# A change to a kernel

A Trainium2 kernel in raw Bass. Each change is traced through the code before it is run; then its result is given, and at the end why.

## The inputs

From the reference program:

~~~python
D_MODEL = 1024
BATCH = 1
SEQ = 512
DEPTH = 2
DEC_BATCH = 8
DEC_SEQ = 16
PAST_LEN = 1024
CHUNK = 64
Q_BLOCK = 128
N_A_LAYERS = max(1, DEPTH // 2)
N_B_LAYERS = DEPTH - N_A_LAYERS
DH_A = 64
H_A = D_MODEL // (2 * DH_A)
DV_A = 2 * DH_A
H_B = 16
DH_B = D_MODEL // H_B
D_FF = ((8 * D_MODEL + 3 * 256 - 1) // (3 * 256)) * 256
ROPE_THETA = 10000.0
EPS = 1e-6
kernel_name = 'yoco_diffattn_stickbreaking_stream_step'
_drawn_inputs = setup_inputs
def setup_inputs(seed: int = 0) -> dict:
    key = jax.random.key(seed)
    ks = jax.random.split(key, 20)
    def nrm(k, shape, scale=1.0):
        return jax.random.normal(k, shape, jnp.float32) * scale
    qkv_cols = 2 * H_A * 2 * DH_A + H_A * DV_A
    return {
        'x_prompt': nrm(ks[0], (BATCH, SEQ, D_MODEL)),
        'x_sample': nrm(ks[1], (DEC_BATCH, DEC_SEQ, D_MODEL)),
        'cache_k_a': nrm(ks[2], (N_A_LAYERS, DEC_BATCH, PAST_LEN, H_A, 2, DH_A)),
        'cache_v_a': nrm(ks[3], (N_A_LAYERS, DEC_BATCH, PAST_LEN, H_A, DV_A)),
        'cache_k_s': nrm(ks[4], (DEC_BATCH, PAST_LEN, H_B, DH_B)),
        'cache_v_s': nrm(ks[5], (DEC_BATCH, PAST_LEN, H_B, DH_B)),
        'norm_mix_g': 1.0 + nrm(ks[6], (DEPTH, D_MODEL), 0.02),
        'norm_ffn_g': 1.0 + nrm(ks[7], (DEPTH, D_MODEL), 0.02),
        'w_qkv_a': nrm(ks[8], (N_A_LAYERS, D_MODEL, qkv_cols), D_MODEL ** -0.5),
        'q_norm_g_a': 1.0 + nrm(ks[9], (N_A_LAYERS, DH_A), 0.02),
        'k_norm_g_a': 1.0 + nrm(ks[10], (N_A_LAYERS, DH_A), 0.02),
        'lambda_a': nrm(ks[11], (N_A_LAYERS, 4, DH_A), 0.1),
        'subln_g_a': 1.0 + nrm(ks[12], (N_A_LAYERS, DV_A), 0.02),
        'w_o_a': nrm(ks[13], (N_A_LAYERS, H_A * DV_A, D_MODEL), (H_A * DV_A) ** -0.5),
        'kv_norm_g': 1.0 + nrm(ks[14], (D_MODEL,), 0.02),
        'w_kv_s': nrm(ks[15], (D_MODEL, 2 * H_B * DH_B), D_MODEL ** -0.5),
        'w_q_b': nrm(ks[16], (N_B_LAYERS, D_MODEL, H_B * DH_B), D_MODEL ** -0.5),
        'w_o_b': nrm(ks[17], (N_B_LAYERS, H_B * DH_B, D_MODEL), (H_B * DH_B) ** -0.5),
        'w_gate_up': nrm(ks[18], (DEPTH, D_MODEL, 2 * D_FF), D_MODEL ** -0.5),
        'w_down': nrm(ks[19], (DEPTH, D_FF, D_MODEL), D_FF ** -0.5),
    }
def setup_inputs(seed=0):
    import zlib
    import numpy as np
    out = dict(_drawn_inputs(seed))
    spreads = {}
    factors = {'norm_ffn_g': 3.348,
     'q_norm_g_a': 3.154,
     'subln_g_a': 4.008,
     'kv_norm_g': 8.28,
     'cache_k_s': 4.686}
    for name, (base, spread) in spreads.items():
        noise = np.random.default_rng([zlib.crc32(name.encode()), seed]).standard_normal(out[name].shape)
        drawn = base * np.exp(spread * noise) if base else spread * noise
        out[name] = __import__('jax').numpy.asarray(drawn.astype(out[name].dtype))
    for name, factor in factors.items():
        out[name] = (out[name] * factor).astype(out[name].dtype)
    return out
~~~

## The kernel

This version passes the check below. Parts that the changes do not touch are left out, as marked.

~~~python
from contextlib import ExitStack, contextmanager
import numpy as np
import concourse.bass as bass
from concourse import mybir
F32 = mybir.dt.float32
F32R = mybir.dt.float32r
ALU = mybir.AluOpType
ACT = mybir.ActivationFunctionType
AX = mybir.AxisListType
P = 128
D = 1024
KT = D // P
SEQ, DEC_B, DEC_T, PAST = 512, 8, 16, 1024
TOK = SEQ + DEC_B * DEC_T
TT = TOK // P
HALF = TOK // 2
DH = 64
D_FF = ((8 * D + 3 * 256 - 1) // (3 * 256)) * 256
UC = 256
QB = SEQ // P
# ... lines 21 to 24 left out
SCALE = DH ** -0.5
# ... lines 26 to 28 left out
C_ID, C_MA, C_MB, C_MS, C_SEL, C_A, C_B, C_COS, C_SIN, C_N = np.cumsum(
# ... lines 30 to 32 left out
class Chain:
    def __init__(self, eng, sem):
        self.eng, self.sem, self.n, self.at = eng, sem, 0, None
    def value(self):
        return self.n if self.at is None else self.at + self.n
    def link(self, ins):
        ins.then_inc(self.sem, 1)
        self.n += 1
        self.eng.wait_ge(self.sem, self.value())
    @contextmanager
    def loop(self, count, steps):
        start = self.n
        with self.eng.Fori(0, count) as i:
            self.at = i * steps if steps else None
            yield i
            assert self.n == start + steps, (self.n - start, steps)
            self.at = None
        self.n = start + count * steps
def program(nc, a_x, a_w, a_ka, a_va, a_ks, a_vs, a_const, a_small, o_y, o_ka, o_va, o_ks, o_vs):
    with ExitStack() as ctx:
        def sem(name):
            return ctx.enter_context(nc.semaphore(name))
        def sb(stack, name, shape, dt=F32):
            return stack.enter_context(nc.sbuf_tensor(name, shape, dt))
        xT = sb(ctx, "xT", [P, KT, TOK])
        work = sb(ctx, "work", [P, KT, TOK])
        qks = sb(ctx, "qks", [P, 2 * KT, P])
        w_raw = sb(ctx, "w_raw", [P, 2, KT, UC])
        w_hi = [sb(ctx, f"w_hi{s}", [P, KT, UC], F32R) for s in range(2)]
        w_lo = [sb(ctx, f"w_lo{s}", [P, KT, UC], F32R) for s in range(2)]
# ... lines 63 to 66 left out
        st = sb(ctx, "st", [P, 96])
        rope_c = sb(ctx, "rope_c", [P, 2, TT, DH])
        rope_s = sb(ctx, "rope_s", [P, 2, TT, DH])
        rows = sb(ctx, "rows", [P, 2, TOK])
        ident = const[:, C_ID:C_ID + P]
        lam = st[:, 0:1]
        neg_lam = st[:, 1:2]
        coef = st[:, 2:3]
        gsub = st[:, 3:4]
        with ExitStack() as s:
            h_hi = sb(s, "h_hi", [P, KT, TOK], F32R)
            h_lo = sb(s, "h_lo", [P, KT, TOK], F32R)
# ... lines 79 to 93 stand in the diff
            kbuf = [sb(s, f"kbuf{g}", [P, 4, PAST]) for g in range(G)]
            vbuf = [sb(s, f"vbuf{g}", [P, KT, 512]) for g in range(G)]
            sp = [sb(s, f"sp{g}", [P, KEYS]) for g in range(G)]
            sw = sb(s, "sw", [P, KEYS])
            swt = [sb(s, f"swt{g}", [P, KT, P]) for g in range(G)]
            swn = [sb(s, f"swn{g}", [DEC_T, P]) for g in range(G)]
            qs = sb(s, "qs", [P, G, 640])
            osb = sb(s, "osb", [32, D])
            vnew = sb(s, "vnew", [DEC_T, G, 512])
            sel_r = [sb(s, f"sel_r{g}", [P, 64]) for g in range(G)]
        with ExitStack() as s:
# ... lines 105 to 109 left out
        ps = ctx.enter_context(nc.psum_tensor("ps", [P, 8, 512], F32))
        def sems(prefix, names):
            return {n: sem(f"{prefix}_{n}") for n in names.split()}
        loaded = sems("in", "const small x raw0 raw1")
        hi_done, lo_done = sem("w_hi_done"), sem("w_lo_done")
        mm = sem("mm")
        act_steps, dve_steps = sem("act_steps"), sem("dve_steps")
        setup = sems("setup", "const lam_in lam_exp done")
        qk = sems("qk", "ev sq ms rstd rot tr tev stored vstored")
        stored = sem("stored")
        settled = sem("settled")
        order = [("qkv", 12, TT), ("oa", 4, 2), ("ff0", sum(CHUNKS) + 4 * len(CHUNKS), 2), ("ks", 4, 2),
# ... lines 122 to 130 left out
        def split_hi(act, ph, j, s):
# ... lines 132 to 137 left out
            nc.scalar.activation(w_hi[s][:, :, :], w_raw[:, s, :, :], ACT.Copy).then_inc(hi_done, 1)
        def split_lo(dve, ph, j, s):
# ... lines 140 to 143 left out
            nc.vector.tensor_tensor(w_lo[s][:, :, :], w_raw[:, s, :, :], w_hi[s][:, :, :].bitcast(F32),
                                    ALU.subtract).then_inc(lo_done, 1)
        def settle(eng):
            eng.sem_inc(settled, 1)
        def mm3(out, s_hi, s_lo, m_hi, m_lo, first, last):
            nc.tensor.matmul(out, s_hi, m_hi, start=first, stop=False, skip_group_check=True)
            nc.tensor.matmul(out, s_hi, m_lo, start=False, stop=False, skip_group_check=True)
            return nc.tensor.matmul(out, s_lo, m_hi, start=False, stop=last, skip_group_check=True)
        class Norm:
            def __init__(self, name, gain, again=False):
                self.gain, self.again = gain, again
                self.s = sems(name, "hi lo" if again else "sq sum ms mean std rstd y hi lo")
# ... lines 156 to 158 left out
            def act(self, act, x_ready, h_free):
                s = self.s
                if not self.again:
                    act.wait_ge(*x_ready)
                    nc.scalar.activation(work[:, :, :], xT[:, :, :], ACT.Square).then_inc(s["sq"], 1)
                    act.wait_ge(s["mean"], 1)
                    nc.scalar.activation(rows[:, 1, :], rows[:, 1, :], ACT.Sqrt).then_inc(s["std"], 1)
                    act.wait_ge(s["y"], 1)
                act.wait_ge(*h_free)
                for t in range(KT):
                    nc.scalar.activation(h_hi[:, t, :], work[:, t, :], ACT.Copy, scale=self.g(t))\
                        .then_inc(s["hi"], 1)
            def dve(self, dve):
                s = self.s
                if not self.again:
                    dve.wait_ge(s["sq"], 1)
                    nc.vector.tensor_reduce(rows[:, 0, :], work[:, :, :].rearrange("p k n -> p n k"),
                                            AX.X, ALU.add).then_inc(s["sum"], 1)
# ... lines 177 to 181 left out
                    nc.vector.reciprocal(rows[:, 0, :], rows[:, 1, :]).then_inc(s["rstd"], 1)
                    dve.wait_ge(s["rstd"], 1)
                    nc.vector.tensor_tensor(work[:, :, :], xT[:, :, :],
                                            rows[:, 0, :].unsqueeze(1).broadcast_to([P, KT, TOK]),
                                            ALU.mult).then_inc(s["y"], 1)
                for t in range(KT):
                    dve.wait_ge(s["hi"], t + 1)
                    nc.vector.scalar_tensor_tensor(h_lo[:, t, :], work[:, t, :], self.g(t),
                                                   h_hi[:, t, :].bitcast(F32), ALU.mult, ALU.subtract)\
                        .then_inc(s["lo"], 1)
            def pe(self, pe):
                if not self.again:
                    pe.wait_ge(self.s["sum"], 1)
                    for h in range(2):
                        last = nc.tensor.matmul(ps[:, h, 0:HALF], ones[:, :],
                                                rows[:, 0, h * HALF:(h + 1) * HALF], start=True, stop=True)
                    last.then_inc(self.s["ms"], 1)
        def token_unit(pe, ph, j, s, ev, ev0, h_ready=None):
# ... lines 200 to 202 left out
            for t in range(TT):
                if ev0 is not None:
                    pe.wait_ge(ev, j * TT + (ev0 + t - TT + 1))
                for k in range(KT):
                    last = mm3(ps[:, t, 0:UC], h_hi[:, k, t * P:(t + 1) * P], h_lo[:, k, t * P:(t + 1) * P],
# ... lines 208 to 219 left out
        def qk_transposes(pe, j):
# ... lines 221 to 223 left out
            for n in range(2):
                for t in range(TT):
                    out = ps[:, 5 + n, t * P:(t + 1) * P] if t < QB else ps[:, 7, n * P:(n + 1) * P]
                    last = nc.tensor.transpose(out, rot[:, t, n * P:(n + 1) * P], ident)
# ... lines 228 to 243 left out
        def qk_dve(dve, ch, j, s, which):
# ... lines 245 to 252 left out
            if not (isinstance(j, int) and j == 0):
                dve.wait_ge(qk["tr"], j)
            if which == 1:
                dve.wait_ge(qk["stored"], (j - 4) * 16) if not (isinstance(j, int) and j == 4) else None
# ... lines 257 to 264 left out
            nc.vector.tensor_tensor(rot, rot, swp, ALU.add).then_inc(qk["rot"], 1)
        def feature_unit(pe, ph, j, s, m_hi, m_lo, kts, bank0, frees, ready=(), ready_last=()):
# ... lines 267 to 269 left out
            for n in range(2):
                if frees[n] is not None:
                    pe.wait_ge(*frees[n])
                for k in range(kts):
# ... lines 274 to 276 left out
                    for i, (w, m) in enumerate(((w_hi[s], m_hi), (w_hi[s], m_lo), (w_lo[s], m_hi))):
                        for h in range(2):
                            last = nc.tensor.matmul(
# ... lines 280 to 282 left out
                last.then_inc(mm, 1)
        def banks(b):
            return ps[:, b:b + 2, 0:HALF]
        def in_pairs(eng, n, step, chain=None, links=0):
# ... lines 287 to 297 left out
        def residual_pe(pe, ph, j0, x0, m_hi, m_lo, kts, ready=(), ready_last=()):
            def step(j, s):
                first = isinstance(j, int) and j == 0
                frees = [(x_done, j * 2 + (x0 + n - 1)) if not (first and x0 == 0) else None for n in range(2)]
                feature_unit(pe, ph, j + j0, s, m_hi, m_lo, kts, 4, frees,
                             ready if first else (), ready_last if first else ())
# ... lines 304 to 306 left out
        def residual_dve(dve, ph, j0):
            def step(j, s):
                split_lo(dve, ph, j + (j0 + 1), 1 - s)
                for n in range(2):
                    dve.wait_ge(mm, tiles_before(ph, j + j0) + (n + 1))
                    x = xT[:, bass.ds(j * 2 + n, 1), :].rearrange("p a (h c) -> p (a h) c", h=2)
                    nc.vector.tensor_tensor(x, banks(4 + 2 * n), x, ALU.add).then_inc(x_done, 1)
            in_pairs(dve, 4, step)
        ff = sems("ff", "gate up hi lo")
        def ffn_pe(pe, ph, f0, x0, h_ready):
            j0 = 0
            for c, n in enumerate(CHUNKS):
                def step(j, s):
                    first = isinstance(j, int) and j == 0 and f0 == 0
                    frees = [None, None] if first else [(ff["gate"], j + f0), (ff["up"], j + f0)]
                    ready = h_ready if isinstance(j, int) and j == 0 and c == 0 else ()
                    feature_unit(pe, ph, j + j0, s, h_hi, h_lo, KT, 0, frees, ready)
                in_pairs(pe, n, step)
                j0, f0 = j0 + n, f0 + n
                residual_pe(pe, ph, j0, x0, gu_hi, gu_lo, n, [(ff["lo"], f0 - 1)], [(ff["lo"], f0)])
                j0, x0 = j0 + 4, x0 + KT
        def ffn_act(act, ph, f0):
            j0 = 0
            for n in CHUNKS:
                def step(j, s):
                    split_hi(act, ph, j + (j0 + 1), 1 - s)
                    act.wait_ge(mm, tiles_before(ph, j + j0) + 1)
                    if not (isinstance(j, int) and j + f0 < 2):
                        act.wait_ge(ff["up"], j + (f0 - 1))
                    nc.scalar.activation(sg[:, s, :].rearrange("p (h c) -> p h c", h=2), banks(0),
                                         ACT.Silu).then_inc(ff["gate"], 1)
                    act.wait_ge(ff["up"], j + (f0 + 1))
                    nc.scalar.activation(gu_hi[:, bass.ds(j, 1), :], gu[:, s:s + 1, :], ACT.Copy)\
                        .then_inc(ff["hi"], 1)
                in_pairs(act, n, step)
# ... lines 342 to 344 left out
        def ffn_dve(dve, ph, f0):
            j0 = 0
            for n in CHUNKS:
                def step(j, s):
                    split_lo(dve, ph, j + (j0 + 1), 1 - s)
                    dve.wait_ge(ff["gate"], j + (f0 + 1))
                    dve.wait_ge(mm, tiles_before(ph, j + j0) + 2)
                    nc.vector.tensor_tensor(gu[:, s, :].rearrange("p (h c) -> p h c", h=2), banks(2),
                                            sg[:, s, :].rearrange("p (h c) -> p h c", h=2), ALU.mult)\
                        .then_inc(ff["up"], 1)
                    dve.wait_ge(ff["up"], j + (f0 + 1))
                    dve.wait_ge(ff["hi"], j + (f0 + 1))
                    nc.vector.tensor_tensor(gu_lo[:, bass.ds(j, 1), :], gu[:, s:s + 1, :],
                                            gu_hi[:, bass.ds(j, 1), :].bitcast(F32), ALU.subtract)\
                        .then_inc(ff["lo"], 1)
                in_pairs(dve, n, step)
# ... lines 361 to 544 stand in the diff
                self.ka, self.va, self.vsrc = ka, va, vnew_src
                self.s = sems("s" + layer, "k0 k1 v0 v1 n0 n1 q s x p wt wev wne pv oev otr o" +
                              (" ln" if self.b else " nm"))
                self.r = 32 if self.b else DEC_T
                self.c = P if self.b else 64
            def schedule(self, eng, chain, links, S, W, V, O):
                S(0, 0)
                W(0, 0)
                loop = chain.loop(DEC_B - 1, links) if chain is not None else eng.Fori(0, DEC_B - 1)
                with loop as b:
                    S(b, 1), V(b, 0), W(b, 1)
# ... lines 556 to 558 left out
            def pool(self, pool, k_begin, v_begin):
                s = self.s
                def load(b, g):
                    n = b * 2 + g
                    if not isinstance(b, int):
                        pool.wait_ge(s["s"], b * 2 + (g - 1))
                        settle(pool)
                    nc.gpsimd.dma_start(kbuf[g][:, :, :].rearrange("p t k -> p (t k)"),
                                        self.ka[bass.ds(n, 1), :, :].rearrange("a p k -> (a p) k"))\
                        .then_inc(s[f"k{g}"], 16)
                    if not isinstance(b, int):
                        pool.wait_ge(s["pv"], b * 2 + (g - 1))
                        settle(pool)
                    nc.gpsimd.dma_start(vbuf[g][:, :, :].rearrange("p t k -> p (t k)"),
                                        self.va[bass.ds(n, 1), :, :].rearrange("a p k -> (a p) k"))\
                        .then_inc(s[f"v{g}"], 16)
                    nc.gpsimd.dma_start(vnew[:, g, :], self.vsrc[bass.ds(b * DEC_T + SEQ, DEC_T),
# ... lines 576 to 584 left out
            def pe(self, pe):
                s = self.s
                def S(b, g):
# ... lines 588 to 597 left out
                    for t in range(4):
                        last = nc.tensor.matmul(ps[:, 2, 0:DEC_T], qs[:, g, t * P:(t + 1) * P],
                                                qks[:, KT + 4 * g + t, bass.ds(b * DEC_T, DEC_T)],
                                                start=t == 0, stop=t == 3 and not self.b, skip_group_check=True)
                    if self.b:
                        last = nc.tensor.matmul(ps[:, 2, 0:DEC_T], constr[:, 0:P], constr[:, C_MS:C_MS + DEC_T],
                                                start=False, stop=True, skip_group_check=True)
                    last.then_inc(s["s"], 1)
                def W(b, g):
# ... lines 607 to 613 left out
                    for k in range(KT + 1):
                        rows = P if k < KT else DEC_T
                        src = sp[g][:, k * P:k * P + rows]
# ... lines 617 to 620 left out
                        if self.b:
                            last = nc.tensor.transpose(out, src, ident)
                        else:
                            last = nc.tensor.matmul(out, src, sel_r[g][:, :], start=True, stop=True,
                                                    skip_group_check=True)
                    last.then_inc(s["wt"], 1)
                def V(b, g):
# ... lines 628 to 633 left out
                    for t in range(4):
# ... lines 635 to 639 left out
                        last = nc.tensor.matmul(out, swn[g][:, t * r:(t + 1) * r], vnew[:, g, t * P:(t + 1) * P],
                                                start=False, stop=True, skip_group_check=True)
                    last.then_inc(s["pv"], 1)
                def O(b):
# ... lines 644 to 646 left out
                    for t in range(KT):
                        last = nc.tensor.transpose(ps[:, 5, 256 + t * r:256 + (t + 1) * r],
                                                   osb[0:r, t * P:(t + 1) * P], const[0:r, 0:r])
                    last.then_inc(s["otr"], 1)
                self.schedule(pe, None, 0, S, W, V, O)
            def act(self, act, ch):
                s = self.s
                z = ps[:, 0:3, :].rearrange("p b c -> p (b c)")[:, 0:KEYS]
                def S(b, g):
# ... lines 656 to 664 left out
                    else:
                        act.wait_ge(s["nm"], n + 1)
                        nc.scalar.activation(sp[g][:, :], z, ACT.Exp, bias=st[:, 16 + g:17 + g], scale=SCALE,
                                             accum_out=st[:, 18 + g:19 + g]).then_inc(s["x"], 1)
                def W(b, g):
                    n = b * 2 + g
                    act.wait_ge(s["wt"], n + 1)
                    if self.b:
                        for h in range(2):
                            last = nc.scalar.activation(
                                swt[g][:, 4 * h:4 * h + 4, :].rearrange("p k c -> p (k c)"),
                                ps[:, 3 + h, :], ACT.Copy)
                    else:
                        last = nc.scalar.activation(swt[g][:, :, 0:64],
# ... lines 679 to 685 left out
            def dve(self, dve, ch, begin):
# ... lines 687 to 716 left out
                        nc.vector.tensor_scalar(m, m, -SCALE, None, ALU.mult).then_inc(s["nm"], 1)
# ... lines 718 to 726 left out
                def O(b):
# ... lines 728 to 730 left out
                    if self.b:
                        nc.vector.tensor_scalar(dst[0:DH], o[0:DH, :, 0:DEC_T], 1.0, None, ALU.mult)
                        last = nc.vector.tensor_scalar(dst[DH:P], o[DH:P, :, DEC_T:], 1.0, None, ALU.mult)
                    else:
                        last = nc.vector.tensor_scalar(dst, o, 1.0, None, ALU.mult)
                    last.then_inc(s["o"], 1)
                self.schedule(dve, ch, 4 if self.b else 6, S, W, lambda b, g: None, O)
        sub = sems("sub", "sq ms mean std rstd y hi lo")
        sqb = [sg, gu]
        def subnorm_act(act, ready):
# ... lines 741 to 747 left out
            for m in range(KT // 2):
# ... lines 749 to 754 left out
                nc.scalar.activation(h_hi[:, 2 * m:2 * m + 2, :], work[:, 2 * m:2 * m + 2, :], ACT.Copy,
                                     scale=gsub).then_inc(sub["hi"], 1)
        def subnorm_pe(pe):
            for m in range(KT // 2):
# ... lines 759 to 761 left out
                for n in range(2):
                    for h in range(2):
                        last = nc.tensor.matmul(ps[:, 4 * (m % 2) + 2 * n + h, 0:HALF], ones[:, :],
                                                sqb[m % 2][:, n, h * HALF:(h + 1) * HALF], start=True, stop=True)
                last.then_inc(sub["ms"], 1)
        def subnorm_dve(dve, ch):
            for m in range(KT // 2):
# ... lines 769 to 771 left out
                nc.vector.tensor_scalar(b.rearrange("p n (h c) -> p (n h) c", h=2),
                                        ps[:, 4 * (m % 2):4 * (m % 2) + 4, 0:HALF], 1.0 / P, EPS,
                                        ALU.mult, ALU.add).then_inc(sub["mean"], 1)
                dve.wait_ge(sub["std"], m + 1)
                ch.link(nc.vector.reciprocal(b, b))
                nc.vector.tensor_tensor(x, x, b, ALU.mult).then_inc(sub["y"], 1)
                dve.wait_ge(sub["hi"], m + 1)
                nc.vector.scalar_tensor_tensor(h_lo[:, 2 * m:2 * m + 2, :], x, gsub,
                                               h_hi[:, 2 * m:2 * m + 2, :].bitcast(F32),
                                               ALU.mult, ALU.subtract).then_inc(sub["lo"], 1)
        kq = sems("b", "kev vev qev hi lo kstored vstored")
        def kq_pe(pe, ph, ev, ready):
            def step(j, s):
                first = isinstance(j, int) and j == 0
                frees = [None, None] if first else [(ev, j * 2 - 1), (ev, j * 2)]
                feature_unit(pe, ph, j, s, h_hi, h_lo, KT, 0, frees, ready if first else ())
            in_pairs(pe, 4, step)
        def kq_act(act, ph, ev, tile0, scale):
            def step(j, s):
                split_hi(act, ph, j + 1, 1 - s)
                for n in range(2):
                    act.wait_ge(mm, tiles_before(ph, j) + (n + 1))
                    t = bass.ds(j * 2 + (tile0 + n), 1)
                    b = 2 * n
                    nc.scalar.activation(qkp[:, t, 0:HALF], ps[:, b:b + 1, 0:HALF], ACT.Copy, scale=scale)
                    nc.scalar.activation(qkp[:, t, HALF:SEQ], ps[:, b + 1:b + 2, 0:SEQ - HALF], ACT.Copy,
                                         scale=scale)
                    nc.scalar.activation(qks[:, t, :], ps[:, b + 1:b + 2, SEQ - HALF:HALF], ACT.Copy,
                                         scale=scale).then_inc(ev, 1)
# ... lines 801 to 808 left out
        def _(sp_):
# ... lines 810 to 823 left out
        def _(pool):
# ... lines 825 to 832 left out
            nc.gpsimd.dma_start(o_va.rearrange("(t p) c -> p t c", p=P), v5[:, :, :]).then_inc(qk["vstored"], 16)
# ... lines 834 to 838 left out
            nc.gpsimd.dma_start(o_ks[:, :, 0:SEQ], qkp[:, KT:2 * KT, :]).then_inc(kq["kstored"], 16)
            nc.gpsimd.dma_start(o_ks[:, :, SEQ:TOK], qks[:, KT:2 * KT, :]).then_inc(kq["kstored"], 16)
            pool.wait_ge(kq["vev"], 4 * TT)
            nc.gpsimd.dma_start(o_vs.rearrange("(t p) c -> p t c", p=P), v5[:, :, :]).then_inc(kq["vstored"], 16)
# ... lines 843 to 847 left out
        def _(act):
            ch = Chain(act, act_steps)
            act.wait_ge(loaded["const"], 16)
            nc.scalar.activation(constr[:, :], const[:, 0:C_SEL], ACT.Copy).then_inc(setup["const"], 1)
            act.wait_ge(setup["lam_in"], 1)
            nc.scalar.activation(st[:, 4:6], st[:, 4:6], ACT.Exp).then_inc(setup["lam_exp"], 1)
# ... lines 854 to 856 left out
            with act.Fori(0, 3) as i:
# ... lines 858 to 862 left out
            for j in range(8, 12):
                split_hi(act, "qkv", j + 1, 1 - j % 2)
                token_evac(act, "qkv", j, lambda t: v5[:, t, (j - 8) * UC:(j - 7) * UC], qk["ev"])
# ... lines 866 to 869 left out
            sa.act(act, ch)
            subnorm_act(act, (sa.s["o"], DEC_B))
            residual_act(act, "oa", 0)
            norms["ffn0"].act(act, (x_done, X_OA), (x_done, X_OA))
            ffn_act(act, "ff0", 0)
            norms["kv"].act(act, (x_done, X_F0), (x_done, X_F0))
            kq_act(act, "ks", kq["kev"], KT, 1.0)
            def vs_step(j, s):
                split_hi(act, "vs", j + 1, 1 - s)
                token_evac(act, "vs", j, lambda t: v5[:, t, bass.ds(j * UC, UC)], kq["vev"])
            in_pairs(act, 4, vs_step)
# ... lines 881 to 886 stand in the diff
            for t in range(KT):
                nc.scalar.activation(h_hi[:, t, :], work[:, t, :], ACT.Copy).then_inc(kq["hi"], 1)
            residual_act(act, "ob", 0)
            norms["ffn1"].act(act, (x_done, X_OB), (x_done, X_OB))
            ffn_act(act, "ff1", sum(CHUNKS))
        @block.vector
        def _(dve):
            ch = Chain(dve, dve_steps)
            nc.vector.memset(ones[:, :], 1.0)
            dve.wait_ge(loaded["small"], 16)
            l4 = small[:, S_LAM:S_N].rearrange("p (a b d) -> p a b d", a=2, b=2)
            tmp = rows[:, 0, 0:2 * DH].rearrange("p (a d) -> p a d", a=2)
            ch.link(nc.vector.tensor_tensor(tmp, l4[:, :, 0, :], l4[:, :, 1, :], ALU.mult))
            nc.vector.tensor_reduce(st[:, 4:6], tmp, AX.X, ALU.add).then_inc(setup["lam_in"], 1)
            dve.wait_ge(setup["lam_exp"], 1)
            ch.link(nc.vector.scalar_tensor_tensor(lam, st[:, 4:5], LAM_INIT, st[:, 5:6], ALU.add, ALU.subtract))
            nc.vector.tensor_scalar(neg_lam, lam, -1.0, None, ALU.mult)
            dve.wait_ge(loaded["const"], 16)
            nc.vector.scalar_tensor_tensor(coef, const[:, C_B:C_B + 1], lam, const[:, C_A:C_A + 1],
                                           ALU.mult, ALU.add)
            nc.vector.tensor_scalar(gsub, small[:, S_SUB:S_SUB + 1], 1.0 - LAM_INIT, None, ALU.mult)
            cos = const[:, C_COS:C_SIN].rearrange("p (t d) -> p t d", t=TT)
            sin = const[:, C_SIN:C_N].rearrange("p (t d) -> p t d", t=TT)
            for w in range(2):
                g = [small[:, S_QK + w * DH + 32 * h:S_QK + w * DH + 32 * h + 32].unsqueeze(1)
                     .broadcast_to([P, TT, 32]) for h in range(2)]
                nc.vector.tensor_tensor(rope_c[:, w, :, 0:32], cos, g[0], ALU.mult)
                nc.vector.tensor_tensor(rope_c[:, w, :, 32:64], cos, g[1], ALU.mult)
                nc.vector.scalar_tensor_tensor(rope_s[:, w, :, 0:32], sin, -1.0, g[1], ALU.mult, ALU.mult)
                last = nc.vector.tensor_tensor(rope_s[:, w, :, 32:64], sin, g[0], ALU.mult)
            last.then_inc(setup["done"], 1)
# ... lines 918 to 920 left out
            for which in range(2):
# ... lines 922 to 941 left out
            for t in range(KT):
                dve.wait_ge(kq["hi"], t + 1)
                nc.vector.tensor_tensor(h_lo[:, t, :], work[:, t, :], h_hi[:, t, :].bitcast(F32), ALU.subtract)\
                    .then_inc(kq["lo"], 1)
# ... lines 946 to 949 left out
        def _(pe):
# ... lines 951 to 953 left out
            pe.wait_ge(norms["mix0"].s["lo"], KT)
# ... lines 955 to 1050 left out
    def split(a, *tail):
        return a[:SEQ].reshape(1, SEQ, *tail), a[SEQ:].reshape(DEC_B, DEC_T, *tail)
    y, ka, va = split(tokens["y"], D), split(tokens["ka"], 8, 2, DH), split(tokens["va"], 8, P)
    ks, vs = split(tokens["ks"], 16, DH), split(tokens["vs"], 16, DH)
    return (y[0], y[1], ka[0][None], va[0][None], ks[0], vs[0], ka[1][None], va[1][None], ks[1], vs[1])
~~~

## The check

Each version is built for the chip and then run in the instruction-level simulator with its race detector on. The run must end, and the outputs must be finite and agree with the reference within bounds. A version can fail by a data race, a semaphore race, a deadlock, NaN or inf, wrong values, a read of memory that it has not written, or a refusal by the build. The simulator fills memory that was never written with NaN and refuses most reads of bytes that still belong to an earlier tile. The race detector takes semaphore waits and drains, with what follows from them, as order. Queue order serves between TensorE's matmuls and transposes, except in the row-tile case below; on another engine it does not order a compute instruction's write after an earlier compute instruction's read, whatever the distance. It also counts as data races, when nothing orders them, two engines on one PSUM bank and 32-partition quadrant, reads included; two matmuls from different row tiles of one tiling mode into one bank and quadrant; and two Pool instructions in which different Q7 cores both read or both write the same 16 partitions, the cores being counted from each operand's start partition. A wait on an engine's compute instruction covers its earlier compute instructions. Most reads of SBUF or PSUM bytes last written under another tensor's name are refused, padding included.

## Change 1, to the kernel above

~~~diff
--- before.py
+++ after.py
@@ -79,15 +79,11 @@
             qkp = sb(s, "qkp", [P, 2 * KT, SEQ])
             v5 = sb(s, "v5", [P, TT, D])
         with ExitStack() as s:
-            qp_hi = sb(s, "qp_hi", [P, 2, SEQ], F32R)
-            qp_lo = sb(s, "qp_lo", [P, 2, SEQ], F32R)
-            kp_hi = sb(s, "kp_hi", [P, SEQ], F32R)
-            kp_lo = sb(s, "kp_lo", [P, SEQ], F32R)
-            vp_hi = sb(s, "vp_hi", [P, 2, QB, P], F32R)
-            vp_lo = sb(s, "vp_lo", [P, 2, QB, P], F32R)
-            wt_hi = sb(s, "wt_hi", [P, 2, 2, QB, P], F32R)
-            wt_lo = sb(s, "wt_lo", [P, 2, 2, QB, P], F32R)
-            pw = sb(s, "pw", [P, 2, SEQ])
+            qp0 = [sb(s, f"qp0_{x}", [P, 2, SEQ], F32R) for x in ("hi", "lo")]
+            kp0 = [sb(s, f"kp0_{x}", [P, SEQ], F32R) for x in ("hi", "lo")]
+            vp0 = [sb(s, f"vp0_{x}", [P, QB, P], F32R) for x in ("hi", "lo")]
+            wt = [sb(s, f"wt_{x}", [P, 2, 2, QB, P], F32R) for x in ("hi", "lo")]
+            pw = sb(s, "pw", [P, 2, 2, SEQ])
             sb(s, "pad_qkv", [P, 2 * KT * SEQ + TT * D])
             pp = sb(s, "pp", [P, 2, 2, SEQ])
         with ExitStack() as s:
@@ -361,184 +357,232 @@
                 j0, f0 = j0 + n, f0 + n
                 residual_dve(dve, ph, j0)
                 j0 += 4
+        w_flat = [x[1][:, :, :].rearrange("p k c -> p (k c)") for x in (w_hi, w_lo)]
+        qp = [[x[:, :, :] for x in qp0],
+              [x[:, 0:2 * SEQ].rearrange("p (c n) -> p c n", c=2) for x in w_flat]]
+        kp = [[x[:, :] for x in kp0], [x[:, 2 * SEQ:3 * SEQ] for x in w_flat]]
+        vp = [[x[:, :, :] for x in vp0],
+              [x[:, 3 * SEQ:4 * SEQ].rearrange("p (j n) -> p j n", j=QB) for x in w_flat]]
         class Prompt:
             def __init__(self, layer):
                 self.b = layer == "B"
-                self.s = sems("p" + layer, "zero hi lo s nm p w tr thi tlo pv o" + (" ln sub" if self.b else ""))
-                self.preps = 5 if self.b else 4
+                self.s = sems("p" + layer, "zero hi lo s p tr thi tlo pv o" + (" abs ln sub" if self.b else " nm w"))
                 self.maps = 2 if self.b else 1
-            def prep(self, t):
+            @staticmethod
+            def wait(eng, which, value):
+                if not (isinstance(value, int) and value <= 0):
+                    eng.wait_ge(which, value)
+            def zero(self, pool):
+                for r in range(2):
+                    for x in qp[r]:
+                        nc.gpsimd.memset(x.bitcast(F32), 0.0).then_inc(self.s["zero"], 1)
+            def walk(self, eng, start, chain, links, step, end):
+                start()
+                def tiles(t):
+                    for r in range(2):
+                        for i in range(QB):
+                            step(t + r, r, i)
+                tiles(0)
+                if chain is not None:
+                    with chain.loop(KT // 2 - 2, links) as a:
+                        tiles(a * 2 + 2)
+                else:
+                    with eng.Fori(0, KT // 2 - 2) as a:
+                        tiles(a * 2 + 2)
+                tiles(KT - 2)
+                end()
+            @staticmethod
+            def ahead(t, r, i, d):
+                t2, i2 = t + (i + d) // QB, (i + d) % QB
+                if isinstance(t2, int) and t2 >= KT:
+                    return None
+                return t2, (r + (i + d) // QB) % 2, i2
+            @staticmethod
+            def prep(t, r):
                 for c in range(2):
-                    r = slice(c * DH, (c + 1) * DH)
-                    yield (qp_hi[r, c:c + 1, :], qp_lo[r, c:c + 1, :], qkp[r, bass.ds(t, 1), :])
-                yield (kp_hi[:, :].unsqueeze(1), kp_lo[:, :].unsqueeze(1), qkp[:, bass.ds(t + KT, 1), :])
-                for c in range(self.maps):
-                    w = P // self.maps
-                    yield (vp_hi[:, c, :, c * w:(c + 1) * w], vp_lo[:, c, :, c * w:(c + 1) * w],
-                           v5[:, 0:QB, bass.ds(t * P + c * w, w)])
-            def zero(self, pool):
-                for x in (qp_hi[:, :, :], qp_lo[:, :, :]):
-                    nc.gpsimd.memset(x.bitcast(F32), 0.0).then_inc(self.s["zero"], 1)
-                if self.b:
-                    for x in (vp_hi[:, :, :, :], vp_lo[:, :, :, :]):
-                        nc.gpsimd.memset(x.bitcast(F32), 0.0).then_inc(self.s["zero"], 1)
-            def pe_s(self, pe, t, i):
-                s, n = self.s, (i + 1) * P
+                    rows = slice(c * DH, (c + 1) * DH)
+                    yield qp[r][0][rows, c:c + 1, :], qp[r][1][rows, c:c + 1, :], qkp[rows, bass.ds(t, 1), :]
+                yield kp[r][0].unsqueeze(1), kp[r][1].unsqueeze(1), qkp[:, bass.ds(t + KT, 1), :]
+                yield vp[r][0], vp[r][1], v5[:, 0:QB, bass.ds(t * P, P)]
+            def pe_s(self, pe, t, r, i):
+                s, n, q = self.s, (i + 1) * P, slice(i * P, (i + 1) * P)
+                if i == 0:
+                    pe.wait_ge(s["lo"], t * 4 + 3)
                 for c in range(2):
-                    if i >= 2:
-                        if self.b:
-                            pe.wait_ge(s["sub"], t * 4 + (i - 1))
-                        else:
-                            pe.wait_ge(s["p"], t * 8 + (2 * (i - 2) + c + 1))
+                    if self.b:
+                        self.wait(pe, s["sub"], t * 4 + (i - 1))
+                    else:
+                        self.wait(pe, s["p"], t * 8 + (2 * (i - 2) + c + 1))
                     b = 2 * (i % 2) + c
-                    q = slice(i * P, (i + 1) * P)
-                    mm3(ps[:, b, 0:n], qp_hi[:, c, q], qp_lo[:, c, q], kp_hi[:, 0:n], kp_lo[:, 0:n], True, False)
+                    mm3(ps[:, b, 0:n], qp[r][0][:, c, q], qp[r][1][:, c, q], kp[r][0][:, 0:n], kp[r][1][:, 0:n],
+                        True, False)
                     m = C_MB if self.b else C_MA
                     nc.tensor.matmul(ps[:, b, q], constr[:, 0:P], constr[:, m:m + P], start=False, stop=True,
                                      skip_group_check=True).then_inc(s["s"], 1)
             def pe_t(self, pe, t, i):
                 s = self.s
-                if self.b:
-                    pe.wait_ge(s["p"], t * 4 + (i + 1))
-                else:
-                    pe.wait_ge(s["w"], t * 4 + (i + 1))
-                    if i >= 2:
-                        pe.wait_ge(s["tlo"], t * 4 + (i - 1))
+                pe.wait_ge(s["p" if self.b else "w"], t * 4 + (i + 1))
+                self.wait(pe, s["tlo"], t * 4 + (i if self.b else i - 1))
                 for c in range(self.maps):
                     for j in range(i + 1):
-                        src = pp[:, i % 2, c, j * P:(j + 1) * P] if self.b else pw[:, i % 2, j * P:(j + 1) * P]
+                        src = (pp if self.b else pw)[:, i % 2, c, j * P:(j + 1) * P]
                         b = 4 + (c if self.b else i % 2)
                         last = nc.tensor.transpose(ps[:, b, j * P:(j + 1) * P], src, ident)
                 last.then_inc(s["tr"], 1)
-            def pe_pv(self, pe, t, i):
+            def pe_pv(self, pe, t, r, i):
                 s = self.s
+                if i == 0:
+                    pe.wait_ge(s["lo"], t * 4 + 4)
+                    self.wait(pe, s["o"], t if self.b else t - 1)
                 pe.wait_ge(s["tlo"], t * 4 + (i + 1))
-                n = self.maps * (i + 1)
-                for k in range(n):
-                    c, j = divmod(k, i + 1)
-                    last = mm3(ps[:, 6, i * P:(i + 1) * P], vp_hi[:, c, j, :], vp_lo[:, c, j, :],
-                               wt_hi[:, i % 2, c, j, :], wt_lo[:, i % 2, c, j, :], k == 0, k == n - 1)
+                for c in range(self.maps):
+                    b = 6 + (c if self.b else r)
+                    for j in range(i + 1):
+                        last = mm3(ps[:, b, i * P:(i + 1) * P], vp[r][0][:, j, :], vp[r][1][:, j, :],
+                                   wt[0][:, i % 2, c, j, :], wt[1][:, i % 2, c, j, :], j == 0, j == i)
                 last.then_inc(s["pv"], 1)
             def pe(self, pe):
-                s = self.s
-                with pe.Fori(0, KT) as t:
-                    pe.wait_ge(s["lo"], t * self.preps + self.preps)
-                    self.pe_s(pe, t, 0)
-                    self.pe_s(pe, t, 1)
-                    for i in range(QB):
-                        self.pe_t(pe, t, i)
-                        if i + 2 < QB:
-                            self.pe_s(pe, t, i + 2)
-                        self.pe_pv(pe, t, i)
-            def act_exp(self, act, t, i):
-                s, n, r = self.s, (i + 1) * P, i % 2
+                def start():
+                    self.pe_s(pe, 0, 0, 0)
+                    self.pe_s(pe, 0, 0, 1)
+                def step(t, r, i):
+                    if nxt := self.ahead(t, r, i, 2):
+                        self.pe_s(pe, *nxt)
+                    self.pe_t(pe, t, i)
+                    if i > 0:
+                        self.pe_pv(pe, t, r, i - 1)
+                    elif not (isinstance(t, int) and t == 0):
+                        self.pe_pv(pe, t - 1, 1 - r, QB - 1)
+                self.walk(pe, start, None, 0, step, lambda: self.pe_pv(pe, KT - 1, 1, QB - 1))
+            def act_exp(self, act, t, r, i):
+                s, n, k = self.s, (i + 1) * P, i % 2
                 for c in range(2):
                     act.wait_ge(s["nm"], t * 8 + (2 * i + c + 1))
-                    if i >= 2:
-                        act.wait_ge(s["w"], t * 4 + (i - 1))
-                    nc.scalar.activation(pp[:, r, c, 0:n], ps[:, 2 * r + c, 0:n], ACT.Exp,
-                                         bias=st[:, 8 + 2 * r + c:9 + 2 * r + c], scale=SCALE,
-                                         accum_out=st[:, 12 + 2 * r + c:13 + 2 * r + c]).then_inc(s["p"], 1)
-            def act_ln(self, act, ch, t, i):
-                s, n, r = self.s, (i + 1) * P, i % 2
+                    self.wait(act, s["w"], t * 4 + (i - 1))
+                    nc.scalar.activation(pp[:, k, c, 0:n], ps[:, 2 * k + c, 0:n], ACT.Exp,
+                                         bias=st[:, 8 + 2 * k + c:9 + 2 * k + c], scale=SCALE,
+                                         accum_out=st[:, 12 + 2 * k + c:13 + 2 * k + c]).then_inc(s["p"], 1)
+            def act_ln(self, act, ch, t, r, i):
+                s, n, k = self.s, (i + 1) * P, i % 2
                 act.wait_ge(s["s"], t * 8 + (2 * i + 2))
-                if i >= 2:
-                    act.wait_ge(s["tr"], t * 4 + (i - 1))
-                x = pp[:, r, :, 0:n]
-                ch.link(nc.scalar.activation(x, ps[:, 2 * r:2 * r + 2, 0:n], ACT.Abs))
+                self.wait(act, s["tr"], t * 4 + (i - 1))
+                x = pp[:, k, :, 0:n]
+                nc.scalar.activation(x, ps[:, 2 * k:2 * k + 2, 0:n], ACT.Abs).then_inc(s["abs"], 1)
+                act.wait_ge(s["abs"], t * 4 + (i + 1))
                 ch.link(nc.scalar.activation(x, x, ACT.Exp, scale=-1.0))
                 nc.scalar.activation(x, x, ACT.Ln, bias=1.0).then_inc(s["ln"], 1)
-            def act_p(self, act, t, i):
-                s, n, r = self.s, (i + 1) * P, i % 2
+            def act_p(self, act, t, r, i):
+                s, n, k = self.s, (i + 1) * P, i % 2
                 act.wait_ge(s["sub"], t * 4 + (i + 1))
-                nc.scalar.activation(pp[:, r, :, 0:n], pw[:, :, 0:n], ACT.Exp).then_inc(s["p"], 1)
+                nc.scalar.activation(pp[:, k, :, 0:n], pw[:, k, :, 0:n], ACT.Exp).then_inc(s["p"], 1)
+            def blocks(self, i):
+                b = 4 if self.b else 4 + i % 2
+                return ps[:, b:b + self.maps, 0:(i + 1) * P].rearrange("p b (j q) -> p b j q", q=P)
             def act_thi(self, act, t, i):
                 s = self.s
                 act.wait_ge(s["tr"], t * 4 + (i + 1))
-                if i >= 2:
-                    act.wait_ge(s["pv"], t * 4 + (i - 1))
-                b = 4 if self.b else 4 + i % 2
-                nc.scalar.activation(wt_hi[:, i % 2, 0:self.maps, 0:i + 1, :],
-                                     ps[:, b:b + self.maps, 0:(i + 1) * P].rearrange("p b (j q) -> p b j q", q=P),
-                                     ACT.Copy).then_inc(s["thi"], 1)
+                self.wait(act, s["pv"], t * 4 + (i - 1))
+                nc.scalar.activation(wt[0][:, i % 2, 0:self.maps, 0:i + 1, :], self.blocks(i), ACT.Copy)\
+                    .then_inc(s["thi"], 1)
+            def act_o(self, act, t, r):
+                act.wait_ge(self.s["pv"], t * 4 + 4)
+                if self.b:
+                    nc.scalar.activation(work[0:DH, bass.ds(t, 1), 0:SEQ], ps[0:DH, 6:7, :], ACT.Copy)
+                    last = nc.scalar.activation(work[DH:P, bass.ds(t, 1), 0:SEQ], ps[DH:P, 7:8, :], ACT.Copy)
+                else:
+                    last = nc.scalar.activation(work[:, bass.ds(t, 1), 0:SEQ], ps[:, 6 + r:7 + r, :], ACT.Copy)
+                last.then_inc(self.s["o"], 1)
             def act(self, act, ch, begin):
                 s = self.s
-                act.wait_ge(s["zero"], 2 * self.maps)
-                for w in begin:
-                    act.wait_ge(*w)
-                with ch.loop(KT, 8 if self.b else 0) as t:
-                    for hi, _, src in self.prep(t):
-                        nc.scalar.activation(hi, src, ACT.Copy).then_inc(s["hi"], 1)
-                    for i in range(2):
-                        self.act_ln(act, ch, t, i) if self.b else self.act_exp(act, t, i)
-                    for i in range(QB):
-                        if self.b:
-                            self.act_p(act, t, i)
-                        self.act_thi(act, t, i)
-                        if i + 2 < QB:
-                            self.act_ln(act, ch, t, i + 2) if self.b else self.act_exp(act, t, i + 2)
-                    act.wait_ge(s["pv"], t * 4 + 4)
-                    nc.scalar.activation(work[:, bass.ds(t, 1), 0:SEQ], ps[:, 6:7, :], ACT.Copy)\
-                        .then_inc(s["o"], 1)
-            def dve_max(self, dve, ch, t, i):
-                s, n, r = self.s, (i + 1) * P, i % 2
+                def split(t, r, ks):
+                    for k, (hi, _, src) in enumerate(self.prep(t, r)):
+                        if k in ks:
+                            if k == 3:
+                                self.wait(act, s["pv"], (t - 1) * 4)
+                            nc.scalar.activation(hi, src, ACT.Copy).then_inc(s["hi"], 1)
+                def scores(t, r, i):
+                    self.act_ln(act, ch, t, r, i) if self.b else self.act_exp(act, t, r, i)
+                def start():
+                    act.wait_ge(s["zero"], 4)
+                    for w in begin:
+                        act.wait_ge(*w)
+                    split(0, 0, (0, 1, 2, 3))
+                    scores(0, 0, 0)
+                    scores(0, 0, 1)
+                    if self.b:
+                        self.act_p(act, 0, 0, 0)
+                def step(t, r, i):
+                    if not (isinstance(t, int) and t == KT - 1) and i in (0, 1):
+                        split(t + 1, 1 - r, ((0, 1, 2), (3,))[i])
+                    if nxt := self.ahead(t, r, i, 2):
+                        scores(*nxt)
+                    if self.b and (nxt := self.ahead(t, r, i, 1)):
+                        self.act_p(act, *nxt)
+                    self.act_thi(act, t, i)
+                    if i == 0 and not (isinstance(t, int) and t == 0):
+                        self.act_o(act, t - 1, 1 - r)
+                self.walk(act, start, ch, 8 if self.b else 0, step, lambda: self.act_o(act, KT - 1, 1))
+            def dve_max(self, dve, ch, t, r, i):
+                s, n, k = self.s, (i + 1) * P, i % 2
                 for c in range(2):
                     dve.wait_ge(s["s"], t * 8 + (2 * i + c + 1))
-                    m = st[:, 8 + 2 * r + c:9 + 2 * r + c]
-                    ch.link(nc.vector.reduce_max(m, ps[:, 2 * r + c, 0:n], AX.X))
+                    m = st[:, 8 + 2 * k + c:9 + 2 * k + c]
+                    ch.link(nc.vector.reduce_max(m, ps[:, 2 * k + c, 0:n], AX.X))
                     nc.vector.tensor_scalar(m, m, -SCALE, None, ALU.mult).then_inc(s["nm"], 1)
-            def dve_combine(self, dve, ch, t, i):
-                s, n, r = self.s, (i + 1) * P, i % 2
+            def dve_combine(self, dve, ch, t, r, i):
+                s, n, k = self.s, (i + 1) * P, i % 2
                 dve.wait_ge(s["p"], t * 8 + (2 * i + 2))
-                if i >= 2:
-                    dve.wait_ge(s["tr"], t * 4 + (i - 1))
-                l = st[:, 12 + 2 * r:14 + 2 * r]
+                self.wait(dve, s["tr"], t * 4 + (i - 1))
+                l = st[:, 12 + 2 * k:14 + 2 * k]
+                w = pw[:, k, 0, 0:n]
                 ch.link(nc.vector.reciprocal(l, l))
                 nc.vector.tensor_scalar(l[:, 1:2], l[:, 1:2], neg_lam, None, ALU.mult)
-                ch.link(nc.vector.tensor_scalar(pw[:, r, 0:n], pp[:, r, 0, 0:n], l[:, 0:1], None, ALU.mult))
-                nc.vector.scalar_tensor_tensor(pw[:, r, 0:n], pp[:, r, 1, 0:n], l[:, 1:2], pw[:, r, 0:n],
-                                               ALU.mult, ALU.add).then_inc(s["w"], 1)
-            def dve_sub(self, dve, ch, t, i):
-                s, n, r = self.s, (i + 1) * P, i % 2
+                ch.link(nc.vector.tensor_scalar(w, pp[:, k, 0, 0:n], l[:, 0:1], None, ALU.mult))
+                nc.vector.scalar_tensor_tensor(w, pp[:, k, 1, 0:n], l[:, 1:2], w, ALU.mult, ALU.add)\
+                    .then_inc(s["w"], 1)
+            def dve_sub(self, dve, ch, t, r, i):
+                s, n, k = self.s, (i + 1) * P, i % 2
+                dve.wait_ge(s["abs"], t * 4 + (i + 1))
+                self.wait(dve, s["p"], t * 4 + (i - 1))
+                z, x = ps[:, 2 * k:2 * k + 2, 0:n], pw[:, k, :, 0:n]
+                ch.link(nc.vector.tensor_scalar(x, z, 0.0, None, ALU.max))
                 dve.wait_ge(s["ln"], t * 4 + (i + 1))
-                if i >= 1:
-                    dve.wait_ge(s["p"], t * 4 + i)
-                z = ps[:, 2 * r:2 * r + 2, 0:n]
-                ch.link(nc.vector.tensor_scalar(pw[:, :, 0:n], z, 0.0, None, ALU.max))
                 for c in range(2):
-                    rev = slice(n - 1, None, -1)
-                    x = pw[:, c, 0:n][:, ::-1]
-                    last = nc.vector.tensor_tensor_scan(x, pp[:, r, c, 0:n][:, ::-1], x, 0.0, ALU.add, ALU.add)
+                    y = x[:, c, ::-1]
+                    last = nc.vector.tensor_tensor_scan(y, pp[:, k, c, 0:n][:, ::-1], y, 0.0, ALU.add, ALU.add)
                 ch.link(last)
-                nc.vector.tensor_tensor(pw[:, :, 0:n], z, pw[:, :, 0:n], ALU.subtract).then_inc(s["sub"], 1)
+                nc.vector.tensor_tensor(x, z, x, ALU.subtract).then_inc(s["sub"], 1)
             def dve_tlo(self, dve, t, i):
                 s = self.s
                 dve.wait_ge(s["thi"], t * 4 + (i + 1))
-                b = 4 if self.b else 4 + i % 2
                 m = slice(0, self.maps)
-                nc.vector.tensor_tensor(wt_lo[:, i % 2, m, 0:i + 1, :],
-                                        ps[:, b:b + self.maps, 0:(i + 1) * P].rearrange("p b (j q) -> p b j q", q=P),
-                                        wt_hi[:, i % 2, m, 0:i + 1, :].bitcast(F32), ALU.subtract)\
+                nc.vector.tensor_tensor(wt[1][:, i % 2, m, 0:i + 1, :], self.blocks(i),
+                                        wt[0][:, i % 2, m, 0:i + 1, :].bitcast(F32), ALU.subtract)\
                     .then_inc(s["tlo"], 1)
             def dve(self, dve, ch):
                 s = self.s
-                dve.wait_ge(s["zero"], 2 * self.maps)
-                with ch.loop(KT, 8 if self.b else 16) as t:
-                    for k, (hi, lo, src) in enumerate(self.prep(t)):
-                        dve.wait_ge(s["hi"], t * self.preps + (k + 1))
-                        nc.vector.tensor_tensor(lo, src, hi.bitcast(F32), ALU.subtract).then_inc(s["lo"], 1)
-                    for i in range(2):
-                        self.dve_sub(dve, ch, t, i) if self.b else self.dve_max(dve, ch, t, i)
+                def split(t, r, ks):
+                    for k, (hi, lo, src) in enumerate(self.prep(t, r)):
+                        if k in ks:
+                            dve.wait_ge(s["hi"], t * 4 + (k + 1))
+                            nc.vector.tensor_tensor(lo, src, hi.bitcast(F32), ALU.subtract).then_inc(s["lo"], 1)
+                scores = self.dve_sub if self.b else self.dve_max
+                def start():
+                    dve.wait_ge(s["zero"], 4)
+                    split(0, 0, (0, 1, 2, 3))
+                    scores(dve, ch, 0, 0, 0)
+                    scores(dve, ch, 0, 0, 1)
                     if not self.b:
-                        self.dve_combine(dve, ch, t, 0)
-                    for i in range(QB):
-                        if not self.b and i + 2 < QB:
-                            self.dve_max(dve, ch, t, i + 2)
-                        self.dve_tlo(dve, t, i)
-                        if self.b and i + 2 < QB:
-                            self.dve_sub(dve, ch, t, i + 2)
-                        if not self.b and i + 1 < QB:
-                            self.dve_combine(dve, ch, t, i + 1)
+                        self.dve_combine(dve, ch, 0, 0, 0)
+                def step(t, r, i):
+                    if not (isinstance(t, int) and t == KT - 1) and i in (0, 1):
+                        split(t + 1, 1 - r, ((0, 1, 2), (3,))[i])
+                    if nxt := self.ahead(t, r, i, 2):
+                        scores(dve, ch, *nxt)
+                    if not self.b and (nxt := self.ahead(t, r, i, 1)):
+                        self.dve_combine(dve, ch, *nxt)
+                    self.dve_tlo(dve, t, i)
+                self.walk(dve, start, ch, 16 if self.b else 32, step, lambda: None)
         class Sample:
             def __init__(self, layer, ka, va, vnew_src):
                 self.b = layer == "B"
@@ -881,6 +925,7 @@
             norms["mix1"].act(act, (x_done, X_F0), (mm, tiles_before("qb", 0)))
             kq_act(act, "qb", kq["qev"], 0, SCALE)
             act.wait_ge(kq["qev"], KT)
+            nc.scalar.preload_act_table_set("natural_log_exp_and_others")
             pb.act(act, ch, [])
             sbb.act(act, ch)
             act.wait_ge(sbb.s["o"], DEC_B)
~~~

### Trace

1. The diff hunk by hunk.
 - Tiles: `vp` shrinks to `[P, QB, P]`, `pw` grows to `[P, 2, 2, SEQ]`, and hi/lo become lists.
 - `w_flat`, `qp`, `kp`, `vp`: a second set of operands (r=1) lies in `w_hi[1]` and `w_lo[1]`.
 - `Prompt`: `zero` now makes four memsets, `walk` software-pipelines (t, i) across heads, splits run one head ahead, PV lags one block, banks 6 and 7 are both used, and semaphore `abs` is new while layer B drops `nm` and `w`.
 - ACT program: `preload_act_table_set("natural_log_exp_and_others")` is added.

2. Space and overlay. Before the pad, old floats were 2048 (qp) + 1024 (kp) + 2048 (vp) + 4096 (wt) + 1024 (pw) = 10240. New: 2048 + 1024 + 1024 + 4096 + 2048 = 10240, which equals `h_hi` plus `h_lo` (2 × 5120). Hence `pp` does not move, and the stack does not grow.

3. Views of the weight slot. `KT*UC` = 2048 floats: qp 0..1023, kp 1024..1535, vp 1536..2047. They are disjoint and keep the tensor's own name and F32R dtype. The memsets use `bitcast(F32)`, as legal for Pool on SBUF.

4. Is slot 1 idle during the prompts? For qkv, `split_hi(act, "qkv", j + 1, 1 - j % 2)` at j=11 fills slot 0, and the next fill of slot 1 is a step of `residual_act(act, "oa", 0)`, after `pa`. For qb, four units end with s=1, again prefetching slot 0. The Pool wait before `zero` is left out. However, the old memsets covered bytes of `h_hi`, which the last unit's matmuls read together with slot 1, so the order the passing version needed covers slot 1 too. DVE's read of `w_hi[1]` in `split_lo` precedes `lo_done` and hence those matmuls. On the far side, `act_o(7)` waits `pv` ≥ 32 before ACT can refill `w_hi[1]`. Idle at both ends.

5. Operand reuse. Splitting head t+1 at step (t,0) overwrites qp/kp of head t-1. Could S(t-1,3) still be reading? ACT has already issued scores (t,1), which waited for S(t,1) through `nm` (A) or `s` (B); PE matmuls complete in order, so S(t-1,3) is over. For vp, `self.wait(act, s["pv"], (t - 1) * 4)` is called with t+1: for head 2 it waits `pv` ≥ 4, the four PVs of head 0. DVE's lo write waits on `hi`, and so inherits both. Unwritten halves of qp stay zero from `zero`, which both engines wait for at 4.

6. Split counts. Order is k=0,1,2 then 3, so `hi`/`lo` advance four per head. S(t,0) waits t*4+3 (q, q, k); PV(t,0) waits t*4+4. For head 1 these are 7 and 8. Correct.

7. Score banks. S(1,0) reuses banks 0,1 from block (0,2): A waits `p` ≥ 8-4+c+1 = 5, 6; B waits `sub` ≥ 3. Both are exactly block 2's counts. For blocks 0 and 1 the values are ≤0 and skipped as Python ints. In B, DVE now reads the score bank before `ln`; does it collide with ACT? `dve.wait_ge(s["abs"], t * 4 + (i + 1))` stands before it, and Exp and Ln then touch only `pp` in SBUF.

8. Transpose banks. A alternates 4 and 5 with `tlo` ≥ t*4+i-1; B uses both with `tlo` ≥ t*4+i. DVE's `tlo` read waits `thi`, so the two readers of one bank are serial.

9. PV banks. A writes 6+r and waits `o` ≥ t-1, i.e. head t-2 on that bank is evacuated. B writes 6 and 7 and waits `o` ≥ t. In B, V has all 128 columns; map 0's rows 0..63 come from bank 6 and map 1's rows 64..127 from bank 7, so the zero padding of V is not missed. Each column group is closed before the next `start`, so clearing the bank's bits harms nothing; the Trainium skill says data stay when `first_mm` clears bits. Bank 7's earlier evacuation in qk precedes the `hi` or `lo` that PE's first score matmul depends on.

10. Buffers `pp`, `pw`, `wt`, `st`. B writes `pw[k]` after `p` ≥ t*4+i-1, i.e. after `act_p` of two blocks back, which itself waited for DVE's `sub`. That orders DVE's own earlier reads as well. Abs overwrites `pp[k]` after `tr` of two blocks back. A's combine has the same `tr` wait; exp waits `w`, which covers the `pp` and the sum slots. `thi` waits `pv` ≥ t*4+i-1 for the `wt` slot. The in-place ACT steps are fenced: Abs by the `abs` wait, Exp by `ch.link`. Both scans are linked through the last one.

11. Chain counts. The loop covers two heads, eight blocks: A DVE (2+2)×8 = 32; B DVE 2×8 = 16; B ACT 1×8 = 8, since Abs has left the chain; A ACT 0. The assertion holds. `walk` covers heads 0,1; 2..5 in two trips; 6,7.

12. Deadlock, layer A, start. PE S2 needs `p` 1,2; DVE max2 then comb1 precede `tlo0`; ACT E2 needs max2 and comb0, then `thi0` needs T0, which needs `w` 1. At (0,1): S3 needs E1, T1 needs comb1, PV0 needs `tlo0`. At (0,2): S(1,0) needs `lo` 7 and E2; `thi2` needs PV0. No backward edge.

13. Layer B. `ln2` waits T0, which waits `p` 1; that is in ACT's `start`. T1 waits `tlo0`, produced in DVE's (0,0) after sub2, whose `ln2` precedes `thi0` on ACT. At (1,0), `act_o(0)` waits PV(0,3), which PE issues after T(1,0); that needs only `p` 5 and `tlo` 4, both from earlier steps. PV(1,0) with `o` ≥ 1 comes a step later. The last heads return `None` from `ahead`, and PE and ACT end with PV(7,3) and `act_o(7,1)`. It runs out cleanly.

14. Afterwards. Sample V writes PSUM only after ACT's sample copies into `swt`, which follow `act_o` on ACT. The sample loads' begin values are left out; `o` still totals 8 and `pv` 32. Only B's `lo` total changed from 40 to 32, and no printed line outside the class uses it.

15. Preload. The set holds exp and ln, and the Trainium skill says cheap functions are in every set. Whether the builder method takes this name cannot be read here; nothing printed contradicts it.

16. Weighing. No fault was followed to a failure. The riskiest new access is the second vp set in weight slot 1, closed by the `(t - 1) * 4` wait on `pv` and, at the end, by `act_o`. What remains open is the unseen Pool wait and the preload call. The forecast is a pass.

Verdict before the run: it passes the check (chance of passing: 83 in 100).

### Result

The version passed the check.

## Why change 1 passed

A near version failed with a data race:

~~~text
PsumBankConflict: PSUM bank conflict (core 0): Activation READ(ps) and the earlier DVE READ(ps) both use PSUM bank 0, partitions 0-31, and nothing orders them: the earlier instruction is DVE instruction #724 and engine Activation is only synchronized with DVE instructions through #722.
Prior Instruction I-3950 : DVE TensorScalarPtr wait:S[pB_s]>=2 out=[dt.float32@pw_set:[[2048, 128], [512, 2], [1, 128]]] in=[dt.float32@ps_set:[[4096, 128], [512, 2], [1, 128]], 0] op0=AluOpType.max reverse0=False op1=AluOpType.bypass reverse1=False apply_transpose=False is_tensor_scalar_addr=False is_scalar_tensor_tensor=False is_tensor_tensor_scan=False negate_second_output=False  update:S[dve_steps]++1
[cut]
~~~

From that version to this one:

~~~diff
--- before.py
+++ after.py
@@ -367,5 +367,5 @@
             def __init__(self, layer):
                 self.b = layer == "B"
-                self.s = sems("p" + layer, "zero hi lo s p tr thi tlo pv o" + (" ln sub" if self.b else " nm w"))
+                self.s = sems("p" + layer, "zero hi lo s p tr thi tlo pv o" + (" abs ln sub" if self.b else " nm w"))
                 self.maps = 2 if self.b else 1
             @staticmethod
@@ -468,5 +468,6 @@
                 self.wait(act, s["tr"], t * 4 + (i - 1))
                 x = pp[:, k, :, 0:n]
-                ch.link(nc.scalar.activation(x, ps[:, 2 * k:2 * k + 2, 0:n], ACT.Abs))
+                nc.scalar.activation(x, ps[:, 2 * k:2 * k + 2, 0:n], ACT.Abs).then_inc(s["abs"], 1)
+                act.wait_ge(s["abs"], t * 4 + (i + 1))
                 ch.link(nc.scalar.activation(x, x, ACT.Exp, scale=-1.0))
                 nc.scalar.activation(x, x, ACT.Ln, bias=1.0).then_inc(s["ln"], 1)
@@ -521,5 +522,5 @@
                     if i == 0 and not (isinstance(t, int) and t == 0):
                         self.act_o(act, t - 1, 1 - r)
-                self.walk(act, start, ch, 16 if self.b else 0, step, lambda: self.act_o(act, KT - 1, 1))
+                self.walk(act, start, ch, 8 if self.b else 0, step, lambda: self.act_o(act, KT - 1, 1))
             def dve_max(self, dve, ch, t, r, i):
                 s, n, k = self.s, (i + 1) * P, i % 2
@@ -542,5 +543,5 @@
             def dve_sub(self, dve, ch, t, r, i):
                 s, n, k = self.s, (i + 1) * P, i % 2
-                dve.wait_ge(s["s"], t * 8 + (2 * i + 2))
+                dve.wait_ge(s["abs"], t * 4 + (i + 1))
                 self.wait(dve, s["p"], t * 4 + (i - 1))
                 z, x = ps[:, 2 * k:2 * k + 2, 0:n], pw[:, k, :, 0:n]
~~~

The place where the near version broke was layer B's score banks. `dve_sub` now starts with a DVE read of `ps[:, 2 * k:2 * k + 2, 0:n]` that no longer waits for Ln, and ACT's Abs reads the same two banks. The rule comes from the check's text, and the message applies it: two engines on one PSUM bank and quadrant must be ordered, reads included. The PSUM page of the Trainium skill says the chip raises an error for two reads too.

Here `act_ln` ends Abs with `.then_inc(s["abs"], 1)`, and `dve_sub` opens with `dve.wait_ge(s["abs"], t * 4 + (i + 1))`. DVE's first read therefore follows Abs; Exp and Ln touch only `pp`.

The near version waited for `dve.wait_ge(s["s"], t * 8 + (2 * i + 2))` instead, which is the same PE event that releases Abs. Its message names the DVE `op0=AluOpType.max` read waiting `S[pB_s]>=2`, that is t=0, i=0, against an Activation read of bank 0; that the latter is Abs is likely, since its operand is cut. The old code was protected by `dve.wait_ge(s["ln"], t * 4 + (i + 1))` standing before the max.

The trace in hindsight. The forecast was right. Step 7 decided it: it asked whether DVE's early score read collides with ACT and quoted the `abs` wait. Step 11's count of 8 for ACT in B holds, since Abs left the chain.

Step 16's "The riskiest new access is the second vp set" is a ranking that the near run does not support: that version broke at the score-bank read of step 7.

Step 14 is false in "Only B's `lo` total changed from 40 to 32": B's `hi` total also fell from 40 to 32, and A's `zero` total rose from 2 to 4. The waits on both inside the class were changed to match, so nothing failed.

Steps 4, 14 and 15 rested partly on left-out lines: the Pool wait before `zero`, the sample's begin values and the preload method. The pass settles all three for the simulator; the chip was not run. The counts in steps 2, 5, 6, 8, 9 and 11 recompute as written.

To carry over. When a change lets one engine read a PSUM bank earlier than before, check that its new wait covers the other engine's last access to that bank, or that the other engine waits for this read, and not merely that both wait for the same matmul.
